# A change to a kernel

A Trainium2 kernel in Tile. Each change is traced through the code before it is run; then its result is given, and at the end why.

## The inputs

From the reference program:

~~~python
D_MODEL = 2048
BATCH = 1
SEQ = 512
DEPTH = 1
CHUNK = 64
Q_BLOCK = 128
EPS = 1e-6
A_HEADS = 8
A_HEAD_DIM = 64
A_V_DIM = 2 * A_HEAD_DIM
A_WIDTH = A_HEADS * A_V_DIM
QK_COLS = A_HEADS * 2 * A_HEAD_DIM
G_GROUPS = 8
G_CHUNK = 128
G_GROUP_DIM = 128
G_WIDTH = G_GROUPS * G_GROUP_DIM
N_BRANCHES = 2
IN_COLS = 2 * QK_COLS + A_WIDTH + 2 * G_WIDTH + N_BRANCHES * D_MODEL
SPLITS = [QK_COLS, 2 * QK_COLS, 2 * QK_COLS + A_WIDTH, 2 * QK_COLS + A_WIDTH + 2 * G_WIDTH]
P_HEADS = 8
P_NKEYS = 128
P_NEXPERTS = P_NKEYS * P_NKEYS
P_KEY_DIM = 256
P_HALF = P_KEY_DIM // 2
P_TOPK = 16
P_TOKEN_BLOCK = 128
kernel_name = "hybrid_diffattn_gmlp_peer_block"
_first_inputs = setup_inputs
_narrow_inputs = setup_inputs
~~~

The reference program's inputs, by name, type and shape:

~~~text
x: float32 [1, 512, 2048]
attn_norm: float32 [1, 2048]
w_in: float32 [1, 2048, 9216]
diff_lambda: float32 [1, 4, 64]
diff_subln: float32 [1, 128]
gmlp_norm: float32 [1, 1024]
gmlp_ws: float32 [1, 8, 128, 128]
gmlp_bs: float32 [1, 8, 128]
w_branch_a: float32 [1, 1024, 2048]
w_branch_b: float32 [1, 1024, 2048]
w_out: float32 [1, 2048, 2048]
ffn_norm: float32 [1, 2048]
peer_wq: float32 [1, 2048, 2048]
peer_subkeys: float32 [1, 2, 128, 128]
peer_u: float32 [1, 16384, 2048]
peer_v: float32 [1, 16384, 2048]
final_norm: float32 [2048]
~~~

## The kernel

This version passes the check below. Parts that the changes do not touch are left out, as marked.

~~~python
import math
from contextlib import ExitStack
import concourse.bass as bass
import concourse.tile as tile
from concourse import mybir
from concourse.masks import make_identity
F32 = mybir.dt.float32
BF16 = mybir.dt.bfloat16
F32R = mybir.dt.float32r
I32 = mybir.dt.int32
U32 = mybir.dt.uint32
AF = mybir.ActivationFunctionType
OP = mybir.AluOpType
AX = mybir.AxisListType
PSUM = bass.MemoryType.PSUM
DRAM = bass.MemoryType.DRAM
P = 128
D = 2048
T = 512
NT = T // P
KT = D // P
EPS = 1e-6
HEADS = 8
GROUPS = 8
TOPK = 16
NEXP = 16384
NE = NEXP // P
LAM_INIT = 0.8 - 0.6 * math.exp(0.0)
NEG = -3.0e38
NS = 1
TD = T - NS * P
SLOTS = HEADS * TOPK
VG = 8
GSTEP = 2
GCH = 16
NCH = TD // GCH
EARLY = 3
Q0, K0, Z0, G0 = 0, 8, 16, 24
V_NAT, Z_NAT, O_NAT = 0, 2, 4
def hybrid_block(ctx, tc, x, attn_norm, w_in, diff_lambda, diff_subln, gmlp_norm, wsT, gmlp_bs,
                 w_ab, w_nat, ffn_norm, w_q, skT, uT, u_emb, v_emb, v_tiles, final_norm, out):
    nc = tc.nc
    mm = nc.tensor.matmul
    const = ctx.enter_context(tc.tile_pool(name="const", bufs=1))
    dram = ctx.enter_context(tc.tile_pool(name="dram", bufs=1, space=DRAM))
    small = ctx.enter_context(tc.tile_pool(name="small", bufs=2))
    ident = const.tile([P, P], F32, name="ident")
    make_identity(nc, ident)
    mhalf = const.tile([P, 1], F32, name="mhalf")
    nc.gpsimd.memset(mhalf, -0.5)
    subln = const.tile([P, 1], F32, name="subln")
    nc.gpsimd.dma_start(subln, diff_subln)
    gmn = const.tile([P, GROUPS], F32, name="gmn")
    nc.gpsimd.dma_start(gmn, gmlp_norm)
    iota_i = const.tile([P, P], I32, name="iota_i")
    nc.gpsimd.iota(iota_i, pattern=[[1, P]], base=0, channel_multiplier=0)
    iota_f = const.tile([P, P], F32, name="iota_f")
    nc.vector.tensor_copy(iota_f, iota_i)
    x1_d = dram.tile([T, D], F32, name="x1_d")
    ga_d = dram.tile([NE // 2, P, 2, TD], F32, name="ga_d")
    g_d = dram.tile([NCH, P, NE, GCH], F32, name="g_d")
    def rsqrt(ss, n, scale, name, meanwhile=None):
        v = small.tile([P, n], F32, name=name + "v")
        y = small.tile([P, n], F32, name=name + "y")
        t = small.tile([P, n], F32, name=name + "t")
        nc.vector.tensor_scalar(v, ss, scale, EPS, op0=OP.mult, op1=OP.add)
        nc.gpsimd.tensor_tensor(y, v, mhalf.to_broadcast([P, n]), op=OP.pow)
        if meanwhile is not None:
            meanwhile()
        nc.vector.tensor_mul(t, y, y)
        nc.vector.tensor_mul(t, t, v)
        nc.vector.tensor_scalar(t, t, -0.5, 1.5, op0=OP.mult, op1=OP.add)
        nc.vector.tensor_mul(y, y, t)
        return y
    queued = mybir.DependencyInfo(mybir.DependencyClass.NoSync, mybir.DependencyReason.DATA)
    def split_low(low, full, high):
        return nc.vector.tensor_tensor(low, full, high.bitcast(F32), op=OP.subtract)
    def bcast_rows(ap, n):
        return bass.AP(tensor=ap.tensor, offset=ap.offset, ap=[[0, P], [1, n]])
    wp = ctx.enter_context(tc.tile_pool(name="wp", bufs=3))
    main = ExitStack()
    hp = main.enter_context(tc.tile_pool(name="hp", bufs=1, side="right"))
    pt_pool = main.enter_context(tc.tile_pool(name="pt", bufs=2, space=PSUM))
    pp_pool = main.enter_context(tc.tile_pool(name="pp", bufs=3, space=PSUM))
    def pp_tile(name="pp"):
        return pp_pool.tile([P, T], F32, tag="pp", name=name)
    def pt_tile(name="pt"):
        return pt_pool.tile([P, NT, P], F32, tag="pt", name=name)
    def load_split_ap(src, shape):
        raw = wp.tile(shape, F32, tag="raw", name="raw", bufs=4)
        nc.sync.dma_start(raw, src)
        hi = wp.tile(shape, F32R, tag="wh", name="wh")
        nc.scalar.copy(hi, raw)
        lo = wp.tile(shape, F32R, tag="wl", name="wl")
        split_low(lo, raw, hi)
        return hi, lo
    def load_split(src, half):
        return load_split_ap(src[half], [P, 8, P])
    def mm3(ps, hi, lo, xh, xl, k0, first, last, c0=0, c1=T):
        for k in range(8):
            mm(ps, hi[:, k, :], xh[:, k0 + k, c0:c1], start=first and k == 0, stop=False)
            mm(ps, hi[:, k, :], xl[:, k0 + k, c0:c1], start=False, stop=False)
            got = mm(ps, lo[:, k, :], xh[:, k0 + k, c0:c1], start=False, stop=last and k == 7)
        return got
    last_mm = [None]
    def project(src, xh, xl, name="pp", cuts=1):
        ps = pp_tile(name)
        ws = [load_split(src, half) for half in range(2)]
        n = T // cuts
        for c in range(0, T, n):
            for half in range(2):
                last_mm[0] = mm3(ps[:, c:c + n], *ws[half], xh, xl, 8 * half, half == 0, half == 1,
                                 c, c + n)
        return ps
    def project_rows(chunk, xh, xl, banks):
        for kk in range(KT // 2):
            hi, lo = load_split_ap(w_nat[chunk][kk], [P, 2, 512])
            for tb in range(NT):
                ts = slice(tb * P, (tb + 1) * P)
                for j in range(2):
                    k = 2 * kk + j
                    mm(banks[tb], xh[:, k, ts], hi[:, j, :], start=k == 0, stop=False)
                    mm(banks[tb], xh[:, k, ts], lo[:, j, :], start=False, stop=False)
                    mm(banks[tb], xl[:, k, ts], hi[:, j, :], start=False, stop=k == KT - 1)
    def transpose4(src, after=None):
        pt = pt_tile()
        for j in range(NT):
            got = nc.tensor.transpose(pt[:, j, :], src[:, j * P:(j + 1) * P], ident)
            if after is not None:
                tc.add_manual_dep(got.ins, after.ins.name, queued, reason="behind the next projection")
        return pt
    def row_scale(scr, src):
        ss = small.tile([P, 1], F32, name="ss")
        nc.scalar.activation(scr, src, AF.Square, accum_out=ss)
        return rsqrt(ss, 1, 1.0 / D, "nr")
    def square_sum(pool, ss, src):
        scr = pool.tile([P, 512], BF16, name="sqs")
        nc.scalar.activation(scr, src, AF.Square, accum_out=ss)
    def norm_columns(hn, src, r, gain, tb, xh, xl):
        for q in range(KT // 4):
            qs = slice(q * 512, (q + 1) * 512)
            nc.vector.scalar_tensor_tensor(hn[:, qs], src[:, qs], r, gain[:, qs],
                                           op0=OP.mult, op1=OP.mult)
            pt = transpose4(hn[:, qs])
            sl = (slice(None), slice(4 * q, 4 * q + 4), slice(tb * P, (tb + 1) * P))
            nc.scalar.copy(xh[sl], pt)
            split_low(xl[sl], pt, xh[sl])
    hH = hp.tile([P, KT, T], F32R, tag="hH", name="hH")
    hL = hp.tile([P, KT, T], F32R, tag="hL", name="hL")
    with tc.tile_pool(name="pre", bufs=2) as pre:
        gain = pre.tile([P, D], F32, name="gain", bufs=1)
        xs = [pre.tile([P, D], F32, name="xt", bufs=NT) for tb in range(NT)]
        nc.sync.dma_start(xs[0], x[0:P, :])
        nc.scalar.dma_start(gain, bcast_rows(attn_norm, D))
        for tb in range(1, NT):
            nc.sync.dma_start(xs[tb], x[tb * P:(tb + 1) * P, :])
        for tb in range(NT):
            hn = pre.tile([P, D], F32, name="hn")
# ... lines 159 to 161 left out
    def branch_tiles(i):
        abp = ab.enter_context(tc.tile_pool(name=f"abp{i}", bufs=1, side="right"))
        abH.append(abp.tile([P, 8, T], F32R, name=f"abH{i}"))
        abL.append(abp.tile([P, 8, T], F32R, name=f"abL{i}"))
    branch_tiles(0)
    with tc.tile_pool(name="att", bufs=2) as att, tc.tile_pool(name="att1", bufs=1) as att1, \
            tc.tile_pool(name="pS", bufs=1, space=PSUM) as pS_pool:
        dist_i = att1.tile([P, T], I32, name="dist_i")
        nc.gpsimd.iota(dist_i, pattern=[[-1, T]], base=T - P, channel_multiplier=1)
        dist = att1.tile([P, T], F32, name="dist")
# ... lines 172 to 174 left out
        dl = att1.tile([P, 4, 64], F32, name="dl")
        nc.gpsimd.dma_start(dl.rearrange("p a b -> p (a b)"), bcast_rows(diff_lambda, 256))
        lp = att1.tile([P, 2, 64], F32, name="lp")
        nc.vector.tensor_mul(lp, dl[:, 0::2, :], dl[:, 1::2, :])
        ls = att1.tile([P, 2], F32, name="ls")
        nc.vector.tensor_reduce(ls, lp, axis=AX.X, op=OP.add)
        le = att1.tile([P, 2], F32, name="le")
        nc.scalar.activation(le, ls, AF.Exp)
        nlam = att1.tile([P, 1], F32, name="nlam")
        nc.vector.tensor_sub(nlam, le[:, 1:2], le[:, 0:1])
        nc.vector.tensor_scalar(nlam, nlam, LAM_INIT, None, op0=OP.subtract)
        def attention_block(h, qb, qT, kT, vN, po):
# ... lines 187 to 190 left out
            pS = pS_pool.tile([P, 2, T], F32, tag="pS", name="pS")
# ... lines 192 to 195 left out
            s = att.tile([P, 2, T], F32, name="s")
# ... lines 197 to 199 left out
            nb = small.tile([P, 2], F32, name="nb")
            nc.vector.tensor_reduce(nb, s[:, :, :kv], axis=AX.X, op=OP.max)
            nc.vector.tensor_scalar(nb, nb, -0.125, None, op0=OP.mult)
            zs = small.tile([P, 2], F32, name="zs")
# ... lines 204 to 206 left out
            rz = small.tile([P, 2], F32, name="rz")
# ... lines 208 to 215 left out
            aT = att.tile([P, NT, P], F32, name="aT")
# ... lines 217 to 219 left out
        def attention_tail(h, po, after=None):
            o = att.tile([P, NT, P], F32, name="o")
            nc.scalar.copy(o, po)
            sq = att.tile([P, NT, P], F32, name="sq", bufs=1)
            nc.vector.tensor_mul(sq, o, o)
            ms = small.tile([P, NT], F32, name="ms")
# ... lines 226 to 229 left out
            oT = att.tile([P, T], F32, name="oT")
# ... lines 231 to 235 left out
        for h in range(HEADS):
            heads = []
            for base in (Q0, K0):
# ... lines 239 to 241 left out
                hi = att.tile([P, T], F32R, tag=f"h{base}", name=f"h{base}")
                nc.scalar.copy(hi, ps)
                lo = att.tile([P, T], F32R, tag=f"l{base}", name=f"l{base}")
# ... lines 245 to 247 left out
            if h % 4 == 0:
                vN = att1.tile([P, NT, 4 * P], F32, name="vN")
                pS = pS_pool.tile([P, 2, T], F32, tag="pS", name="pv")
                banks = [pp_tile("pv"), pp_tile("pv"), pS[:, 0, :], pS[:, 1, :]]
# ... lines 252 to 254 left out
            po = pS_pool.tile([P, NT, P], F32, tag="po", name="po")
# ... lines 256 to 260 left out
    with tc.tile_pool(name="gm", bufs=2, reuse_waits="tile") as gm, \
            tc.tile_pool(name="gm1", bufs=1, reuse_waits="tile") as gm1, \
            tc.tile_pool(name="pn", bufs=3, reuse_waits="tile", space=PSUM) as pn_pool:
        ws = gm1.tile([P, GROUPS, P], F32, name="ws")
# ... lines 265 to 267 left out
        bs = gm1.tile([P, GROUPS, P], F32, name="bs")
        nc.gpsimd.dma_start(bs.rearrange("p a b -> p (a b)"), bcast_rows(gmlp_bs, GROUPS * P))
        vv = gm1.tile([P, NT, GROUPS * P], F32, name="vv")
        ssq = gm1.tile([P, NT, 2], F32, name="vsq")
        for c in range(2):
            cs = slice(512 * c, 512 * c + 512)
            banks = [pp_tile("vv") if tb % 2 else pn_pool.tile([P, T], F32, name="pn") for tb in range(NT)]
# ... lines 275 to 278 left out
        ss = small.tile([P, NT], F32, name="vss")
        nc.vector.tensor_reduce(ss, ssq, axis=AX.X, op=OP.add)
# ... lines 281 to 283 left out
        for g in range(GROUPS):
            ps = project(w_in[Z0 + g], hH, hL, "uu")
            ut = gm.tile([P, T], F32, tag="zt", name="ut")
# ... lines 287 to 290 left out
            ob = gm.tile([P, NT, P], F32, name="ob")
# ... lines 292 to 299 left out
    mgp = mid.enter_context(tc.tile_pool(name="mgp", bufs=1, reuse_waits="tile"))
    mT = mgp.tile([P, KT, T], F32, name="mT")
    with tc.tile_pool(name="gt", bufs=2, reuse_waits="tile") as gt:
        for n in range(KT):
            for br in range(2):
                pg = project(w_in[G0 + KT * br + n], hH, hL, "gate")
                sg = gt.tile([P, T], F32, name="sg")
# ... lines 307 to 316 left out
    mH = hp.tile([P, KT, T], F32R, tag="hH", name="mH")
    mL = hp.tile([P, KT, T], F32R, tag="hL", name="mL")
# ... lines 319 to 322 left out
    sparse = ExitStack()
    spp = sparse.enter_context(tc.tile_pool(name="spp", bufs=1, reuse_waits="tile", side="right"))
    with tc.tile_pool(name="res", bufs=1, reuse_waits="tile") as res, \
            tc.tile_pool(name="res2", bufs=2, reuse_waits="tile") as res2, \
            tc.tile_pool(name="pn", bufs=3, reuse_waits="tile", space=PSUM) as pn_pool:
        x1 = res.tile([P, NT, D], F32, name="x1")
        ssq = res.tile([P, NT, 4], F32, name="ssq")
        nc.sync.dma_start(x1, x.rearrange("(b p) d -> p b d", p=P))
        gain = res.tile([P, D], F32, name="gain2")
        nc.gpsimd.dma_start(gain, bcast_rows(ffn_norm, D))
        for c in range(4):
            cs = slice(512 * c, 512 * c + 512)
            banks = [pp_tile("wo") if tb % 2 else pn_pool.tile([P, T], F32, name="pn") for tb in range(NT)]
# ... lines 336 to 339 left out
        ss = small.tile([P, NT], F32, name="x1s")
        nc.vector.tensor_reduce(ss, ssq, axis=AX.X, op=OP.add)
        rows = rsqrt(ss, NT, 1.0 / D, "xr")
        h2H = hp.tile([P, KT, T], F32R, tag="hH", name="h2H")
        h2L = hp.tile([P, KT, T], F32R, tag="hL", name="h2L")
        for tb in range(NT):
            nc.gpsimd.dma_start(x1_d[tb * P:(tb + 1) * P, :], x1[:, tb, :])
            hn = (spp if tb < NS else res2).tile([P, D], F32, name=f"hn2{tb < NS}")
# ... lines 348 to 350 left out
    keep = ctx.enter_context(tc.tile_pool(name="keep", bufs=1, reuse_waits="tile"))
    gat = ctx.enter_context(tc.tile_pool(name="gat", bufs=3, reuse_waits="tile"))
    slot_e = keep.tile([P, SLOTS], I32, name="slot_e")
    slot_g = keep.tile([P, SLOTS], F32, name="slot_g")
    slot_a = keep.tile([P, SLOTS], F32, name="slot_a")
    gap = ctx.enter_context(tc.tile_pool(name="gap", bufs=2, reuse_waits="tile"))
    gb_stack, rt = ExitStack(), ExitStack()
    gbp = gb_stack.enter_context(tc.tile_pool(name="gbp", bufs=2, reuse_waits="tile"))
    rtp = rt.enter_context(tc.tile_pool(name="rtp", bufs=1, reuse_waits="tile"))
    pg_pool = main.enter_context(tc.tile_pool(name="pg", bufs=3, reuse_waits="tile", space=PSUM))
    sk = rtp.tile([P, 2, P], F32, name="sk")
    nc.gpsimd.dma_start(sk, skT)
    score = [rtp.tile([P, 2 * HEADS, P], F32, name=f"score{tb}") for tb in range(EARLY, NT)]
    def lists(tb):
        k = tb % EARLY
        return (rtp.tile([P, 2 * HEADS, TOPK], F32, tag=f"tv{k}", name=f"tv{tb}"),
                rtp.tile([P, 2 * HEADS, TOPK], U32, tag=f"ti{k}", name=f"ti{tb}"),
                rtp.tile([P, HEADS, TOPK], F32, tag=f"cv{k}", name=f"cv{tb}"),
                rtp.tile([P, HEADS, TOPK], U32, tag=f"ci{k}", name=f"ci{tb}"))
    def top16(val, idx, src, scr):
        nc.vector.max(val[:, 0:8], src)
        nc.vector.max_index(idx[:, 0:8], val[:, 0:8], src)
        nc.vector.match_replace(scr, val[:, 0:8], src, NEG)
        nc.vector.max(val[:, 8:16], scr)
        nc.vector.max_index(idx[:, 8:16], val[:, 8:16], scr)
    def top_keys(tb, n, src):
        tv, ti = top[tb][:2]
        scr = rtp.tile([P, P], F32, name="tscr", bufs=2)
        top16(tv[:, n, :], ti[:, n, :], src, scr)
    def top_pairs(tb, h):
        tv, _, cv, ci = top[tb]
        cand = rtp.tile([P, TOPK, TOPK], F32, name="cand")
        nc.vector.tensor_tensor(
            cand, tv[:, 2 * h, :].unsqueeze(2).to_broadcast([P, TOPK, TOPK]),
            tv[:, 2 * h + 1, :].unsqueeze(1).to_broadcast([P, TOPK, TOPK]), op=OP.add)
        scr = rtp.tile([P, TOPK * TOPK], F32, name="cscr")
        top16(cv[:, h, :], ci[:, h, :], cand.rearrange("p a b -> p (a b)"), scr)
    feed = [(uT[i][half], [P, 8, P]) for i in range(NE) for half in range(2)]
    feed += [(v_tiles[g0 + e][q], [P, 2, 512])
             for g0 in range(0, NE // 2, VG // 2) for q in range(4) for e in range(VG // 2)]
    raws, halves = [], []
    def weights(k):
        while len(raws) < min(k + 7, len(feed)):
            src, shape = feed[len(raws)]
            raws.append(wp.tile(shape, F32, tag="raw", name="raw", bufs=4))
            nc.sync.dma_start(raws[-1], src)
            if len(halves) < min(k + 3, len(raws)):
                split_next()
        while len(halves) < min(k + 3, len(raws)):
            split_next()
        return halves[k][:2]
    def split_next():
        src, shape = raws[len(halves)], feed[len(halves)][1]
        hi = wp.tile(shape, F32R, tag="wh", name="wh")
        nc.scalar.copy(hi, src)
        lo = wp.tile(shape, F32R, tag="wl", name="wl")
        halves.append((hi, lo, split_low(lo, src, hi)))
    top = {tb: lists(tb) for tb in range(EARLY)}
    for n in range(2 * HEADS):
        ps = project(w_q[n], h2H, h2L, "wq", 2 if n == 0 else 1)
        qt = rtp.tile([P, T], F32, name="qt", bufs=2)
        nc.scalar.copy(qt, ps)
        pt = pt_tile("psc")
        for tb in range(NT):
            mm(pt[:, tb, :], qt[:, tb * P:(tb + 1) * P], sk[:, n % 2, :], start=True, stop=True)
        for tb in range(EARLY, NT):
# ... lines 417 to 419 left out
        for tb in range(EARLY):
# ... lines 421 to 423 left out
    state = {}
    def route(tb):
# ... lines 426 to 434 left out
        gate = slot_g.rearrange("p (h k) -> p h k", h=HEADS) if tb < NS else \
            rtp.tile([P, HEADS, TOPK], F32, name="gate")
# ... lines 437 to 439 left out
        gs = small.tile([P, HEADS], F32, name="gs")
        nc.vector.tensor_reduce(gs, gate, axis=AX.X, op=OP.add)
        nc.vector.reciprocal(gs, gs)
        nc.vector.tensor_mul(gate, gate, gs.unsqueeze(2).to_broadcast([P, HEADS, TOPK]))
        tif = rtp.tile([P, 2 * HEADS, TOPK], F32, name="tif")
# ... lines 445 to 448 left out
        for p in range(2):
            ru = rtp.tile([P, P], U32, name="ru")
# ... lines 451 to 454 left out
            rf = rtp.tile([P, HEADS, TOPK], F32, name="rf")
            nc.vector.tensor_copy(rf.rearrange("p a b -> p (a b)"), ru)
            sel = rtp.tile([P, HEADS, TOPK], F32, name=f"sel{p}")
            for hh in range(0, HEADS, 2):
                hs = slice(hh, hh + 2)
                oh = rtp.tile([P, 2, TOPK, TOPK], F32, name="oh")
# ... lines 461 to 470 left out
        if tb < NS:
            ef = rtp.tile([P, SLOTS], F32, name="ef")
            nc.vector.scalar_tensor_tensor(ef, cols[0], float(P), cols[1], op0=OP.mult, op1=OP.add)
            nc.vector.tensor_copy(slot_e, ef)
            state[tb] = True
            return
        pt = pt_tile("prt")
        for j, t in enumerate(cols + [gate.rearrange("p a b -> p (a b)")]):
            nc.tensor.transpose(pt[:, j, :], t, ident)
        idx = gbp.tile([P, 2, P], F32, name="idx")
        nc.vector.tensor_copy(idx, pt[:, 0:2, :])
        high = gbp.tile([P, P], F32R, name="high")
        nc.scalar.copy(high, pt[:, 2, :])
        low = gbp.tile([P, P], F32R, name="low")
        split_low(low, pt[:, 2, :], high)
        yield 1.0
        state[tb] = (idx, high.bitcast(F32), low.bitcast(F32))
    built = []
    def gate_ones(td):
        idx, high, low = state[NS + td // P]
        ts = slice(td % P, td % P + GSTEP)
        hot = []
        for p in range(2):
            o = gbp.tile([P, GSTEP, P], BF16 if p else F32R, name=f"o{p}", bufs=3 - p)
            nc.vector.tensor_tensor(
                o, iota_f.unsqueeze(1).to_broadcast([P, GSTEP, P]),
                idx[:, p, ts].unsqueeze(2).to_broadcast([P, GSTEP, P]), op=OP.is_equal)
            hot.append(o)
        return {"td": td, "parts": (high[:, ts], low[:, ts]), "hot": hot}
    def gate_scale(g):
        g["og"] = gbp.tile([P, GSTEP, 2, P], F32R, name="og")
        for j in range(GSTEP):
            for i in range(2):
                nc.scalar.mul(g["og"][:, j, i, :], g["hot"][1][:, j, :], g["parts"][i][:, j:j + 1])
    def gate_matmul(g):
        g["pg"] = pg_pool.tile([P, GSTEP, 2 * P], F32, name="pgt")
        for j in range(GSTEP):
            mm(g["pg"][:, j, :], g["hot"][0][:, j, :], g["og"][:, j, :, :].rearrange("p a b -> p (a b)"),
               start=True, stop=True)
    def gate_high(g):
        at = g["td"] % GCH
        if at == 0:
            built.append(gbp.tile([P, NE, GCH], F32, tag="gs", name="gs", bufs=2))
        g["to"] = built[-1][:, :, at:at + GSTEP].rearrange("p a t -> p t a")
        nc.scalar.copy(g["to"], g["pg"][:, :, :P])
    def gate_low(g):
        nc.vector.tensor_tensor(g["to"], g["to"], g["pg"][:, :, P:], op=OP.add)
    def gates():
        line = [None] * 4
        td, full = 0, None
        while td < TD or any(line) or full is not None:
            if full is not None:
                nc.scalar.dma_start(g_d[full], built[full])
                full = None
            if line[3]:
                gate_low(line[3])
                if line[3]["td"] % GCH == GCH - GSTEP:
                    full = line[3]["td"] // GCH
            if line[2]:
                gate_high(line[2])
            if line[1]:
                gate_matmul(line[1])
            if line[0]:
                gate_scale(line[0])
            now = None
            if td < TD and NS + td // P in state:
                now = gate_ones(td)
                td += GSTEP
            line = [now] + line[:3]
            yield
    def routes():
        for tb in range(NT):
            yield from route(tb)
    paced = mybir.DependencyInfo(mybir.DependencyClass.Sync, mybir.DependencyReason.DATA)
    def spread(i, first, last, total):
        return max(0, min(total, (i + 1 - first) * total // (last - first)))
    def gather(table, s):
        g = gat.tile([P, D], F32, tag="gat", name="gat")
        got = nc.gpsimd.indirect_dma_start(
            out=g, out_offset=None, in_=table,
            in_offset=bass.IndirectOffsetOnAxis(ap=slot_e[:, s:s + 1], axis=0))
        tc.add_manual_dep(got.ins, halves[-1][2].ins.name, paced,
                          reason="row sets spread over the dense products")
        return g
    rgen, ggen = routes(), gates()
    credit, fetched, dotted, rows = 0.0, 0, 0, {}
    ordered = ExitStack()
    ordered.enter_context(tc.manual_schedule())
    def finish(i, ps):
        ga = gap.tile([P, TD], F32, name="ga")
        nc.scalar.activation(ga, ps, AF.Gelu)
        nc.scalar.dma_start(ga_d[i // 2][:, i % 2, :], ga)
    nb, NG = NT - NS, NE // VG
    gas, gms, As, pools = {}, {}, {}, {}
    def load_ga(u):
        if u < 4 * NG:
            gas[u] = pools["vp"].tile([P, 2, TD], F32, name="vga", bufs=4)
            nc.sync.dma_start(gas[u], ga_d[u])
    def load_g(grp):
        if grp < NG:
            gms[grp] = pools["vp"].tile([P, NCH, VG, GCH], F32, name="vg", bufs=2)
            nc.sync.dma_start(
                gms[grp], g_d[:, :, grp * VG:(grp + 1) * VG, :].rearrange("c p e t -> p c e t"))
    def gated(u):
        if u < 4 * NG:
            for j in range(2):
                av = gas[u][:, j, :].rearrange("p (c t) -> p c t", c=NCH)
                nc.gpsimd.tensor_tensor(av, av, gms[u // 4][:, :, 2 * (u % 4) + j, :], op=OP.mult)
    def split_gated(u):
        if u < 4 * NG:
            grp, e0 = u // 4, 2 * (u % 4)
            pool = pools["accp" if grp % 2 else "vp"]
            for j in range(2):
                aH = pool.tile([P, TD], F32R, tag=f"aH{e0 + j}", name="aH", bufs=1)
                nc.scalar.copy(aH, gas[u][:, j, :])
                aL = pool.tile([P, TD], F32R, tag=f"aL{e0 + j}", name="aL", bufs=1)
                split_low(aL, gas[u][:, j, :], aH)
                As[grp, e0 + j] = aH, aL
    def open_pool(name, side, bufs=1):
        pools[name] = ctx.enter_context(
            tc.tile_pool(name=name, bufs=bufs, side=side, reuse_waits="tile"))
    before = None
    for i in range(NE):
        ps = pp_tile("pa")[:, :TD]
        for half in range(2):
            hi, lo = weights(2 * i + half)
            mm3(ps, hi, lo, h2H, h2L, 8 * half, half == 0, half == 1, NS * P)
# ... lines 598 to 600 left out
            if dotted < spread(step - 5, 16, 2 * NE - 5, SLOTS):
                g = rows.pop(dotted)
                nc.vector.scalar_tensor_tensor(g, g, 1.0, h2n, op0=OP.mult, op1=OP.mult,
                                               accum_out=slot_a[:, dotted:dotted + 1])
                dotted += 1
            if fetched < spread(step, 16, 2 * NE - 5, SLOTS):
# ... lines 607 to 610 left out
            if half == 1 and rgen is not None:
                credit += 0.0 if i < 2 else 3.4 if i < 11 else 1.1
                while credit > 0 and rgen is not None:
# ... lines 614 to 617 left out
                    else:
# ... lines 619 to 635 left out
        before = i, ps
    finish(*before)
    assert (0, VG - 1) in As and dotted == fetched == SLOTS
# ... lines 639 to 641 left out
    accp = pools["accp"]
    with tc.tile_pool(name="pv", bufs=6, space=PSUM, reuse_waits="tile") as pv_pool:
        sums = accp.tile([P, nb, 4], F32, name="sums")
        def settle(u, pv):
            q = u % 4
            cs = slice(512 * q, 512 * q + 512)
            for tb in range(nb):
                nc.vector.tensor_add(acc[:, tb, cs], acc[:, tb, cs], pv[tb])
                if u >= 4 * NG - 4:
                    square_sum(accp, sums[:, tb, q:q + 1], acc[:, tb, cs])
            if 4 * NG - 4 <= u < 4 * NG - 1:
                final_gain(cs)
        def final_gain(cs):
            for tb in range(nb):
                nc.vector.tensor_mul(acc[:, tb, cs], acc[:, tb, cs], fgain[:, cs])
        acc = accp.tile([P, nb, D], F32, name="acc")
        acc0 = accp.tile([P, D], F32, name="acc0")
        fgain = accp.tile([P, D], F32, name="fgain")
        nc.scalar.activation(slot_a, slot_a, AF.Gelu)
        nc.vector.tensor_mul(slot_a, slot_a, slot_g)
        fetched, added, k, before = 0, 0, 2 * NE, None
        def add_row():
            g = rows.pop(added)
            nc.vector.scalar_tensor_tensor(acc0, g, slot_a[:, added:added + 1], acc0,
                                           op0=OP.mult, op1=OP.add)
        units = 4 * NG
        for u in range(units):
            grp, q = divmod(u, 4)
            pv = [pv_pool.tile([P, 512], F32, name="pvt") for _ in range(nb)]
            for w in range(VG // 2):
                hi, lo = weights(k)
                k += 1
                for tb in range(nb):
                    ts = slice(tb * P, (tb + 1) * P)
                    for j in range(2):
                        aH, aL = As[grp, 2 * w + j]
                        opens, ends = w == 0 and j == 0, w == VG // 2 - 1 and j == 1
                        mm(pv[tb], aH[:, ts], hi[:, j, :], start=opens, stop=False)
                        mm(pv[tb], aH[:, ts], lo[:, j, :], start=False, stop=False)
                        mm(pv[tb], aL[:, ts], hi[:, j, :], start=False, stop=ends)
                if w == 0:
                    if q == 0:
                        load_g(grp + 2)
                    gated(u + 4)
                elif w == 1:
                    split_gated(u + 4)
                    load_ga(u + 8)
                if w == (2 if u > 1 else 3) and before is not None:
                    settle(*before)
                if u == 0:
                    cs = slice(512 * w, 512 * w + 512)
                    nc.scalar.dma_start(acc[:, :, cs],
                                        x1_d[NS * P:, cs].rearrange("(b p) d -> p b d", p=P))
                if u == 1 and w == 0:
                    nc.scalar.dma_start(acc0, x1_d[:P, :])
                if u == 4 and w == 0:
                    nc.scalar.dma_start(fgain, bcast_rows(final_norm, D))
                if u > 1 and added < fetched and (w % 2 == 1 or w == 0 and u % 4 == 0):
                    add_row()
                    added += 1
                    if added == SLOTS:
                        scr = gat.tile([P, D], F32, tag="gat", name="gat")
                        r0 = row_scale(scr, acc0)
                elif added == SLOTS and r0 is not None:
                    nc.vector.scalar_tensor_tensor(scr, acc0, r0, fgain, op0=OP.mult, op1=OP.mult)
                    nc.scalar.dma_start(out[:P, :], scr)
                    r0 = None
                if (u, w) > (1, 0) and fetched < SLOTS and fetched - added < 3:
                    rows[fetched] = gather(v_emb, fetched)
                    fetched += 1
            before = u, pv
        assert added == fetched == SLOTS, (added, fetched)
        settle(*before)
        ss = small.tile([P, nb], F32, name="fs")
        nc.vector.tensor_reduce(ss, sums, axis=AX.X, op=OP.add)
        r = rsqrt(ss, nb, 1.0 / D, "fr", lambda: final_gain(slice(1536, D)))
        for tb in range(nb):
            y = gat.tile([P, D], F32, tag="gat", name="gat")
            for half in range(2):
                cs = slice(1024 * half, 1024 * half + 1024)
                if half:
                    nc.scalar.mul(y[:, cs], acc[:, tb, cs], r[:, tb:tb + 1])
                else:
                    nc.vector.tensor_scalar(y[:, cs], acc[:, tb, cs], r[:, tb:tb + 1], None, op0=OP.mult)
                (nc.scalar if half else nc.sync).dma_start(
                    out[(NS + tb) * P:(NS + tb + 1) * P, cs], y[:, cs])
        ordered.close()
_ARGS = ["x", "attn_norm", "w_in", "diff_lambda", "diff_subln", "gmlp_norm", "wsT", "gmlp_bs", "w_ab",
         "w_nat", "ffn_norm", "w_q", "skT", "uT", "u_emb", "v_emb", "v_tiles",
         "final_norm"]
def _layout(inputs):
    import numpy as np
    a = {k: np.asarray(v) for k, v in inputs.items()}
    def tiles(w):
        k, n = w.shape
        return w.reshape(k // 1024, 8, P, n // P, P).transpose(3, 0, 2, 1, 4)
    def rows(w):
        k, n = w.shape
        return w.reshape(k // 256, 2, P, n // 512, 512).transpose(3, 0, 2, 1, 4)
    w = a["w_in"][0]
    got = {
# ... lines 743 to 758 left out
        "v_tiles": a["peer_v"][0].reshape(P, NE // 2, 2, 4, 512).transpose(1, 3, 0, 2, 4),
# ... lines 760 to 762 left out
def kernel(**inputs):
# ... lines 764 to 767 left out
    for name, a in _layout(inputs).items():
        arrays[f"in_{name}"] = a
        aps.append(nc.dram_tensor(f"in_{name}", a.shape, mybir.dt.from_np(a.dtype),
                                  kind="ExternalInput").ap())
    out = nc.dram_tensor("out_y", (T, D), F32, kind="ExternalOutput").ap()
# ... lines 773 to 777 left out
~~~

## The check

Each version is built for the chip and then run in the instruction-level simulator with its race detector on. The run must end, and the outputs must be finite and agree with the reference within bounds. A version can fail by a data race, a semaphore race, a deadlock, NaN or inf, wrong values, a read of memory that it has not written, or a refusal by the build. The simulator fills memory that was never written with NaN and refuses most reads of bytes that still belong to an earlier tile. Tile gives a tile its slot at its first write; tiles of one tag take their slots in the order in which the code first writes them, while other ready work may be reordered; a deadlock over slots is found when the kernel is built.

## Change 1, to the kernel above

~~~diff
--- before.py
+++ after.py
@@ -28,8 +28,13 @@
 LAM_INIT = 0.8 - 0.6 * math.exp(0.0)
 NEG = -3.0e38
 NS = 1
-TD = T - NS * P
+XT = 32
+XJ = P // XT
+T0 = NS * P + XT
+TD = T - T0
 SLOTS = HEADS * TOPK
+XS = SLOTS // XJ
+SETS = SLOTS + XS
 VG = 8
 GSTEP = 2
 GCH = 16
@@ -56,7 +61,14 @@
     nc.gpsimd.iota(iota_i, pattern=[[1, P]], base=0, channel_multiplier=0)
     iota_f = const.tile([P, P], F32, name="iota_f")
     nc.vector.tensor_copy(iota_f, iota_i)
+    fold = const.tile([P, P], F32, name="fold")
+    nc.vector.tensor_add(fold[:, :XT], ident[:, :XT], ident[:, XT:2 * XT])
+    for j in range(2, XJ):
+        nc.vector.tensor_add(fold[:, :XT], fold[:, :XT], ident[:, j * XT:(j + 1) * XT])
+    for j in range(1, XJ):
+        nc.vector.tensor_copy(fold[:, j * XT:(j + 1) * XT], fold[:, :XT])
     x1_d = dram.tile([T, D], F32, name="x1_d")
+    h2x_d = dram.tile([XT, D], F32, name="h2x_d")
     ga_d = dram.tile([NE // 2, P, 2, TD], F32, name="ga_d")
     g_d = dram.tile([NCH, P, NE, GCH], F32, name="g_d")
     def rsqrt(ss, n, scale, name, meanwhile=None):
@@ -348,11 +360,19 @@
             if tb < NS:
                 h2n = hn
             norm_columns(hn, x1[:, tb, :], rows[:, tb:tb + 1], gain, tb, h2H, h2L)
+            if tb == NS:
+                nc.gpsimd.dma_start(h2x_d, hn[:XT, :])
     keep = ctx.enter_context(tc.tile_pool(name="keep", bufs=1, reuse_waits="tile"))
     gat = ctx.enter_context(tc.tile_pool(name="gat", bufs=3, reuse_waits="tile"))
     slot_e = keep.tile([P, SLOTS], I32, name="slot_e")
     slot_g = keep.tile([P, SLOTS], F32, name="slot_g")
     slot_a = keep.tile([P, SLOTS], F32, name="slot_a")
+    xslot_e = keep.tile([P, XS], I32, name="xslot_e")
+    xslot_g = keep.tile([P, XS], F32, name="xslot_g")
+    xslot_a = keep.tile([P, XS], F32, name="xslot_a")
+    def slot(what, s):
+        t, x = {"e": (slot_e, xslot_e), "a": (slot_a, xslot_a)}[what]
+        return t[:, s:s + 1] if s < SLOTS else x[:, s - SLOTS:s - SLOTS + 1]
     gap = ctx.enter_context(tc.tile_pool(name="gap", bufs=2, reuse_waits="tile"))
     gb_stack, rt = ExitStack(), ExitStack()
     gbp = gb_stack.enter_context(tc.tile_pool(name="gbp", bufs=2, reuse_waits="tile"))
@@ -386,8 +406,7 @@
         scr = rtp.tile([P, TOPK * TOPK], F32, name="cscr")
         top16(cv[:, h, :], ci[:, h, :], cand.rearrange("p a b -> p (a b)"), scr)
     feed = [(uT[i][half], [P, 8, P]) for i in range(NE) for half in range(2)]
-    feed += [(v_tiles[g0 + e][q], [P, 2, 512])
-             for g0 in range(0, NE // 2, VG // 2) for q in range(4) for e in range(VG // 2)]
+    feed += [(v_tiles[grp][n], [P, 8, P]) for grp in range(NE // VG) for n in range(KT)]
     raws, halves = [], []
     def weights(k):
         while len(raws) < min(k + 7, len(feed)):
@@ -468,12 +487,21 @@
                 nc.vector.tensor_reduce(sel[:, hs].rearrange("p h k -> p (h k)"), ohf, axis=AX.X, op=OP.add)
                 yield 1.8
             cols.append(sel.rearrange("p h k -> p (h k)"))
-        if tb < NS:
+        if tb <= NS:
             ef = rtp.tile([P, SLOTS], F32, name="ef")
             nc.vector.scalar_tensor_tensor(ef, cols[0], float(P), cols[1], op0=OP.mult, op1=OP.add)
+        if tb < NS:
             nc.vector.tensor_copy(slot_e, ef)
             state[tb] = True
             return
+        if tb == NS:
+            ei = rtp.tile([XT, SLOTS], I32, name="ei")
+            nc.vector.tensor_copy(ei, ef[:XT, :])
+            gf = gate.rearrange("p a b -> p (a b)")
+            for j in range(XJ):
+                js, ps = slice(j * XS, (j + 1) * XS), slice(j * XT, (j + 1) * XT)
+                nc.scalar.dma_start(xslot_e[ps, :], ei[:, js])
+                nc.scalar.dma_start(xslot_g[ps, :], gf[:XT, js])
         pt = pt_tile("prt")
         for j, t in enumerate(cols + [gate.rearrange("p a b -> p (a b)")]):
             nc.tensor.transpose(pt[:, j, :], t, ident)
@@ -487,8 +515,8 @@
         state[tb] = (idx, high.bitcast(F32), low.bitcast(F32))
     built = []
     def gate_ones(td):
-        idx, high, low = state[NS + td // P]
-        ts = slice(td % P, td % P + GSTEP)
+        idx, high, low = state[(T0 + td) // P]
+        ts = slice((T0 + td) % P, (T0 + td) % P + GSTEP)
         hot = []
         for p in range(2):
             o = gbp.tile([P, GSTEP, P], BF16 if p else F32R, name=f"o{p}", bufs=3 - p)
@@ -503,40 +531,35 @@
             for i in range(2):
                 nc.scalar.mul(g["og"][:, j, i, :], g["hot"][1][:, j, :], g["parts"][i][:, j:j + 1])
     def gate_matmul(g):
-        g["pg"] = pg_pool.tile([P, GSTEP, 2 * P], F32, name="pgt")
+        g["pg"] = pg_pool.tile([P, GSTEP, P], F32, name="pgt")
         for j in range(GSTEP):
-            mm(g["pg"][:, j, :], g["hot"][0][:, j, :], g["og"][:, j, :, :].rearrange("p a b -> p (a b)"),
-               start=True, stop=True)
-    def gate_high(g):
+            for i in range(2):
+                mm(g["pg"][:, j, :], g["hot"][0][:, j, :], g["og"][:, j, i, :], start=i == 0, stop=i == 1)
+    def gate_out(g):
         at = g["td"] % GCH
         if at == 0:
             built.append(gbp.tile([P, NE, GCH], F32, tag="gs", name="gs", bufs=2))
-        g["to"] = built[-1][:, :, at:at + GSTEP].rearrange("p a t -> p t a")
-        nc.scalar.copy(g["to"], g["pg"][:, :, :P])
-    def gate_low(g):
-        nc.vector.tensor_tensor(g["to"], g["to"], g["pg"][:, :, P:], op=OP.add)
+        nc.scalar.copy(built[-1][:, :, at:at + GSTEP].rearrange("p a t -> p t a"), g["pg"])
     def gates():
-        line = [None] * 4
+        line = [None] * 3
         td, full = 0, None
         while td < TD or any(line) or full is not None:
             if full is not None:
                 nc.scalar.dma_start(g_d[full], built[full])
                 full = None
-            if line[3]:
-                gate_low(line[3])
-                if line[3]["td"] % GCH == GCH - GSTEP:
-                    full = line[3]["td"] // GCH
             if line[2]:
-                gate_high(line[2])
+                gate_out(line[2])
+                if line[2]["td"] % GCH == GCH - GSTEP:
+                    full = line[2]["td"] // GCH
             if line[1]:
                 gate_matmul(line[1])
             if line[0]:
                 gate_scale(line[0])
             now = None
-            if td < TD and NS + td // P in state:
+            if td < TD and (T0 + td) // P in state:
                 now = gate_ones(td)
                 td += GSTEP
-            line = [now] + line[:3]
+            line = [now] + line[:2]
             yield
     def routes():
         for tb in range(NT):
@@ -548,7 +571,7 @@
         g = gat.tile([P, D], F32, tag="gat", name="gat")
         got = nc.gpsimd.indirect_dma_start(
             out=g, out_offset=None, in_=table,
-            in_offset=bass.IndirectOffsetOnAxis(ap=slot_e[:, s:s + 1], axis=0))
+            in_offset=bass.IndirectOffsetOnAxis(ap=slot("e", s), axis=0))
         tc.add_manual_dep(got.ins, halves[-1][2].ins.name, paced,
                           reason="row sets spread over the dense products")
         return g
@@ -560,7 +583,9 @@
         ga = gap.tile([P, TD], F32, name="ga")
         nc.scalar.activation(ga, ps, AF.Gelu)
         nc.scalar.dma_start(ga_d[i // 2][:, i % 2, :], ga)
-    nb, NG = NT - NS, NE // VG
+    NG = NE // VG
+    blocks = [(a, min(TD, a + P - (T0 + a) % P)) for a in [0] + [c for c in range(1, TD) if (T0 + c) % P == 0]]
+    nb = len(blocks)
     gas, gms, As, pools = {}, {}, {}, {}
     def load_ga(u):
         if u < 4 * NG:
@@ -594,16 +619,16 @@
         ps = pp_tile("pa")[:, :TD]
         for half in range(2):
             hi, lo = weights(2 * i + half)
-            mm3(ps, hi, lo, h2H, h2L, 8 * half, half == 0, half == 1, NS * P)
+            mm3(ps, hi, lo, h2H, h2L, 8 * half, half == 0, half == 1, T0)
             step = 2 * i + half
             if ggen is not None and next(ggen, "end") == "end":
                 ggen = None
-            if dotted < spread(step - 5, 16, 2 * NE - 5, SLOTS):
+            if dotted < spread(step - 5, 16, 2 * NE - 5, SETS):
                 g = rows.pop(dotted)
-                nc.vector.scalar_tensor_tensor(g, g, 1.0, h2n, op0=OP.mult, op1=OP.mult,
-                                               accum_out=slot_a[:, dotted:dotted + 1])
+                nc.vector.scalar_tensor_tensor(g, g, 1.0, h2n if dotted < SLOTS else h2x,
+                                               op0=OP.mult, op1=OP.mult, accum_out=slot("a", dotted))
                 dotted += 1
-            if fetched < spread(step, 16, 2 * NE - 5, SLOTS):
+            if fetched < spread(step, 16, 2 * NE - 5, SETS):
                 rows[fetched] = gather(u_emb, fetched)
                 fetched += 1
             if half == 0 and before is not None:
@@ -615,6 +640,10 @@
                     if cost is None:
                         rgen = None
                         rt.close()
+                        h2x = sparse.enter_context(tc.tile_pool(
+                            name="xp", bufs=1, side="right", reuse_waits="tile")).tile([P, D], F32, name="h2x")
+                        for j in range(XJ):
+                            nc.scalar.dma_start(h2x[j * XT:(j + 1) * XT, :], h2x_d)
                     else:
                         credit -= cost
             if "vp" not in pools and rgen is None and ggen is None:
@@ -635,96 +664,128 @@
                     load_g(1)
         before = i, ps
     finish(*before)
-    assert (0, VG - 1) in As and dotted == fetched == SLOTS
+    assert (0, VG - 1) in As and dotted == fetched == SETS
     sparse.close()
     main.close()
     open_pool("accp", "right")
     accp = pools["accp"]
-    with tc.tile_pool(name="pv", bufs=6, space=PSUM, reuse_waits="tile") as pv_pool:
+    with tc.tile_pool(name="pv", bufs=4, space=PSUM, reuse_waits="tile") as pv_pool, \
+            tc.tile_pool(name="py", bufs=4, space=PSUM, reuse_waits="tile") as py_pool:
+        accT = accp.tile([P, KT, TD], F32, name="accT")
+        acc0 = accp.tile([P, D], F32, name="acc0")
+        accx = accp.tile([P, D], F32, name="accx")
+        fgain = accp.tile([P, D], F32, name="fgain")
         sums = accp.tile([P, nb, 4], F32, name="sums")
-        def settle(u, pv):
-            q = u % 4
+        for a, g in ((slot_a, slot_g), (xslot_a, xslot_g)):
+            nc.scalar.activation(a, a, AF.Gelu)
+            nc.vector.tensor_mul(a, a, g)
+        fetched, added, k, before = 0, 0, 2 * NE, None
+        last = KT * (NG - 1)
+        ys, yps = [], {}
+        def settle(step, pv):
+            grp, n = divmod(step, KT)
+            if grp == 0:
+                nc.scalar.copy(accT[:, n, :], pv)
+            else:
+                nc.vector.tensor_add(accT[:, n, :], accT[:, n, :], pv)
+        def turn(n):
+            q = n // 4
+            if n % 4 == 0:
+                for b in range(nb):
+                    yps[b] = py_pool.tile([P, 4, P], F32, name="yps")
+            for b, (c0, c1) in enumerate(blocks):
+                nc.tensor.transpose(yps[b][:c1 - c0, n % 4, :], accT[:, n, c0:c1], ident)
+        def gather_out(q):
             cs = slice(512 * q, 512 * q + 512)
-            for tb in range(nb):
-                nc.vector.tensor_add(acc[:, tb, cs], acc[:, tb, cs], pv[tb])
-                if u >= 4 * NG - 4:
-                    square_sum(accp, sums[:, tb, q:q + 1], acc[:, tb, cs])
-            if 4 * NG - 4 <= u < 4 * NG - 1:
+            for b, (c0, c1) in enumerate(blocks):
+                y = ys[b][:c1 - c0, cs]
+                nc.vector.tensor_add(y, y, yps[b][:c1 - c0].rearrange("p a b -> p (a b)"))
+                scr = accp.tile([P, 512], BF16, name="sqs", bufs=2)
+                nc.scalar.activation(scr[:c1 - c0], y, AF.Square, accum_out=sums[:c1 - c0, b, q:q + 1])
+            if q < 3:
                 final_gain(cs)
         def final_gain(cs):
-            for tb in range(nb):
-                nc.vector.tensor_mul(acc[:, tb, cs], acc[:, tb, cs], fgain[:, cs])
-        acc = accp.tile([P, nb, D], F32, name="acc")
-        acc0 = accp.tile([P, D], F32, name="acc0")
-        fgain = accp.tile([P, D], F32, name="fgain")
-        nc.scalar.activation(slot_a, slot_a, AF.Gelu)
-        nc.vector.tensor_mul(slot_a, slot_a, slot_g)
-        fetched, added, k, before = 0, 0, 2 * NE, None
-        def add_row():
-            g = rows.pop(added)
-            nc.vector.scalar_tensor_tensor(acc0, g, slot_a[:, added:added + 1], acc0,
-                                           op0=OP.mult, op1=OP.add)
-        units = 4 * NG
-        for u in range(units):
-            grp, q = divmod(u, 4)
-            pv = [pv_pool.tile([P, 512], F32, name="pvt") for _ in range(nb)]
-            for w in range(VG // 2):
-                hi, lo = weights(k)
-                k += 1
-                for tb in range(nb):
-                    ts = slice(tb * P, (tb + 1) * P)
-                    for j in range(2):
-                        aH, aL = As[grp, 2 * w + j]
-                        opens, ends = w == 0 and j == 0, w == VG // 2 - 1 and j == 1
-                        mm(pv[tb], aH[:, ts], hi[:, j, :], start=opens, stop=False)
-                        mm(pv[tb], aH[:, ts], lo[:, j, :], start=False, stop=False)
-                        mm(pv[tb], aL[:, ts], hi[:, j, :], start=False, stop=ends)
-                if w == 0:
-                    if q == 0:
-                        load_g(grp + 2)
-                    gated(u + 4)
-                elif w == 1:
-                    split_gated(u + 4)
-                    load_ga(u + 8)
-                if w == (2 if u > 1 else 3) and before is not None:
-                    settle(*before)
-                if u == 0:
-                    cs = slice(512 * w, 512 * w + 512)
-                    nc.scalar.dma_start(acc[:, :, cs],
-                                        x1_d[NS * P:, cs].rearrange("(b p) d -> p b d", p=P))
-                if u == 1 and w == 0:
-                    nc.scalar.dma_start(acc0, x1_d[:P, :])
-                if u == 4 and w == 0:
-                    nc.scalar.dma_start(fgain, bcast_rows(final_norm, D))
-                if u > 1 and added < fetched and (w % 2 == 1 or w == 0 and u % 4 == 0):
-                    add_row()
-                    added += 1
-                    if added == SLOTS:
-                        scr = gat.tile([P, D], F32, tag="gat", name="gat")
-                        r0 = row_scale(scr, acc0)
-                elif added == SLOTS and r0 is not None:
-                    nc.vector.scalar_tensor_tensor(scr, acc0, r0, fgain, op0=OP.mult, op1=OP.mult)
-                    nc.scalar.dma_start(out[:P, :], scr)
-                    r0 = None
-                if (u, w) > (1, 0) and fetched < SLOTS and fetched - added < 3:
-                    rows[fetched] = gather(v_emb, fetched)
-                    fetched += 1
-            before = u, pv
-        assert added == fetched == SLOTS, (added, fetched)
+            for b, (c0, c1) in enumerate(blocks):
+                nc.vector.tensor_mul(ys[b][:c1 - c0, cs], ys[b][:c1 - c0, cs], fgain[:c1 - c0, cs])
+        def add_row(s):
+            g = rows.pop(s)
+            acc = acc0 if s < SLOTS else accx
+            nc.vector.scalar_tensor_tensor(acc, g, slot("a", s), acc, op0=OP.mult, op1=OP.add)
+        def finish_rows(acc, t0, n):
+            scr = gat.tile([P, D], F32, tag="gat", name="gat")
+            r = row_scale(scr, acc)
+            nc.vector.scalar_tensor_tensor(scr, acc, r, fgain, op0=OP.mult, op1=OP.mult)
+            nc.scalar.dma_start(out[t0:t0 + n, :], scr[:n, :])
+        def fold_rows():
+            for q in range(4):
+                cs = slice(512 * q, 512 * q + 512)
+                ps = py_pool.tile([P, 4, P], F32, name="yps").rearrange("p a b -> p (a b)")
+                mm(ps, fold, accx[:, cs], start=True, stop=True)
+                nc.scalar.copy(accx[:, cs], ps)
+        for step in range(KT * NG):
+            grp, n = divmod(step, KT)
+            u, w = divmod(step, 4)
+            hi, lo = weights(k)
+            k += 1
+            pv = pv_pool.tile([P, TD], F32, name="pvt")
+            for j in range(VG):
+                aH, aL = As[grp, j]
+                mm(pv, hi[:, j, :], aH, start=j == 0, stop=False)
+                mm(pv, hi[:, j, :], aL, start=False, stop=False)
+                mm(pv, lo[:, j, :], aH, start=False, stop=j == VG - 1)
+            if w == 0:
+                if n == 0:
+                    load_g(grp + 2)
+                gated(u + 4)
+            elif w == 1:
+                split_gated(u + 4)
+                load_ga(u + 8)
+            if before is not None:
+                settle(*before)
+                if before[0] >= last:
+                    turn(before[0] - last)
+                    if before[0] % 4 == 3:
+                        gather_out((before[0] - last) // 4)
+            before = step, pv
+            if step == 1:
+                nc.scalar.dma_start(acc0, x1_d[:P, :])
+                nc.gpsimd.memset(accx, 0.0)
+                nc.scalar.dma_start(accx[:XT, :], x1_d[P:T0, :])
+            if step == 8:
+                nc.scalar.dma_start(fgain, bcast_rows(final_norm, D))
+            if added < spread(step - 4, 4, last - 14, SETS):
+                add_row(added)
+                added += 1
+                if added == SLOTS:
+                    finish_rows(acc0, 0, P)
+                if added == SETS:
+                    fold_rows()
+                    finish_rows(accx, P, XT)
+            if fetched < spread(step, 4, last - 14, SETS):
+                rows[fetched] = gather(v_emb, fetched)
+                fetched += 1
+            if step == last:
+                for b, (c0, c1) in enumerate(blocks):
+                    ys.append(gat.tile([P, D], F32, tag="gat", name="gat"))
+                    nc.scalar.dma_start(ys[b][:c1 - c0, :], x1_d[T0 + c0:T0 + c1, :])
+        assert added == fetched == SETS, (added, fetched)
         settle(*before)
+        turn(KT - 1)
+        gather_out(3)
         ss = small.tile([P, nb], F32, name="fs")
         nc.vector.tensor_reduce(ss, sums, axis=AX.X, op=OP.add)
         r = rsqrt(ss, nb, 1.0 / D, "fr", lambda: final_gain(slice(1536, D)))
-        for tb in range(nb):
-            y = gat.tile([P, D], F32, tag="gat", name="gat")
+        for b, (c0, c1) in enumerate(blocks):
+            y = ys[b]
             for half in range(2):
                 cs = slice(1024 * half, 1024 * half + 1024)
                 if half:
-                    nc.scalar.mul(y[:, cs], acc[:, tb, cs], r[:, tb:tb + 1])
+                    nc.scalar.mul(y[:c1 - c0, cs], y[:c1 - c0, cs], r[:c1 - c0, b:b + 1])
                 else:
-                    nc.vector.tensor_scalar(y[:, cs], acc[:, tb, cs], r[:, tb:tb + 1], None, op0=OP.mult)
+                    nc.vector.tensor_scalar(y[:c1 - c0, cs], y[:c1 - c0, cs], r[:c1 - c0, b:b + 1], None,
+                                            op0=OP.mult)
                 (nc.scalar if half else nc.sync).dma_start(
-                    out[(NS + tb) * P:(NS + tb + 1) * P, cs], y[:, cs])
+                    out[T0 + c0:T0 + c1, cs], y[:c1 - c0, cs])
         ordered.close()
 _ARGS = ["x", "attn_norm", "w_in", "diff_lambda", "diff_subln", "gmlp_norm", "wsT", "gmlp_bs", "w_ab",
          "w_nat", "ffn_norm", "w_q", "skT", "uT", "u_emb", "v_emb", "v_tiles",
@@ -756,7 +817,7 @@
         "uT": a["peer_u"][0].reshape(P, NE, 2, 8, P).transpose(1, 2, 4, 3, 0),
         "u_emb": a["peer_u"][0],
         "v_emb": a["peer_v"][0],
-        "v_tiles": a["peer_v"][0].reshape(P, NE // 2, 2, 4, 512).transpose(1, 3, 0, 2, 4),
+        "v_tiles": a["peer_v"][0].reshape(P, NE // VG, VG, KT, P).transpose(1, 3, 0, 2, 4),
         "final_norm": a["final_norm"].reshape(1, D),
     }
     return {k: np.ascontiguousarray(got[k]) for k in _ARGS}
~~~

### Trace

1. Hunks in order.
- Constants: `XT=32`, `XJ=4`, `T0=160`, `TD=352`, `XS=32`, `SETS=160`; `NCH=22`.
- New `fold` (const) and `h2x_d` (DRAM, [32, 2048]); `ga_d` and `g_d` shrink.
- `hn[:XT]` of block 1 is stored to `h2x_d`.
- `xslot_e/g/a` ([128, 32]) in `keep`, plus the selector `slot`.
- `feed` takes `v_tiles[grp][n]` as [P, 8, P].
- `route`: `ef` for blocks 0 and 1, `ei`, and eight small DMAs into `xslot_e/g`.
- Gates: token offset `T0`, a PSUM tile [P, 2, 128], the high and low parts added in PSUM, a line of three stages.
- `gather`, the dense loop's counters (`SETS`), and `h2x` in a new right-side pool `xp`.
- Value phase rewritten: `accT`, `accx`, `pv` (4 banks), `py` (4 banks), `blocks`, `ys`, `sums`, `turn`, `gather_out`, `fold_rows`.
- `_layout`: `v_tiles` becomes a transpose of (P, 16, 8, 16, 128).

2. Constants. `TD = 512-160 = 352`; 352/16 = 22 exactly, and 352 fp32 is 1408 B, below a 2 KiB bank. `blocks`: the starts are 0 and each c with (160+c)%128 == 0, which gives 96 and 224. The ends are min(352, 0+128-32) = 96, 224 and 352. So `blocks = [(0,96),(96,224),(224,352)]` and `nb = 3`. The first block has only 96 rows.

3. `fold`: columns 0..31 are the sum of four identity slices, then copied three times, so `fold[k,m] = 1` when k%32 == m%32. All 128 columns are written before `mm(ps, fold, accx[:, cs], ...)`. Group sums come out on every partition, of which `finish_rows(accx, P, XT)` stores the first 32.

4. Are the extra slots written under the right layout? `xslot_e[ps, :] <- ei[:, js]` places slot j*32+s of token 128+t on partition 32j+t. `h2x[j*XT:(j+1)*XT, :] <- h2x_d` repeats the 32 rows alike. The four j values cover all 128 partitions of `xslot_e`, `xslot_g` and `h2x`. `xslot_a` gets its columns from `accum_out=slot("a", dotted)` for 128..159. `gate` is normalised before `gf` is read. Each byte has a writer.

5. Gates. For td=0 the token is 160: `state[1]`, columns 32..33. For td=96: `state[2]`, column 0. For td=350: token 510, `state[3]`, column 126. In PSUM, j=0 runs `start` then accumulates, and only then j=1 starts. The Trainium skill's PSUM page says that a start clears the bank's written bits but not its data, so the finished j=0 sums survive. `gate_out` copies after both. The stage with td%16 == 14 marks `full`, and the DMA goes on the next trip.

6. `gat` has three slots. In the dense loop, fetched after a step is (step-15)*160//235 and dotted is (step-20)*160//235. Five steps are 3.40 sets, so up to four row sets can be outstanding, where the earlier rate (2.72) gave at most three. Does the fourth gather deadlock? Pool waits for a dot product that DVE issues one step later; that dot needs its own, earlier gather and the DVE queue ahead of it. The code already has this shape: `weights(1)` issues an eighth `raw` while raws 3 to 6 fill all four buffers, and the freeing split is written after it, inside `manual_schedule`. So a first write ahead of the freeing reader is not in itself a cycle. A cycle would need ACT or DVE to wait, before that dot, on a Pool `gated` queued behind the gather. The calls that decide it are in left-out lines 619 to 635, so this stays a risk without a finding.

7. Value phase, `gat` again: fetched is (step-3)*160//222, added is (step-7)*160//222. Four steps are 2.88 sets, so at most three are live. `added == 128` falls at step 185: fetched is then 130, two rows are live, and `scr` takes the third slot. Row 130 is gathered after it and can take the slot of `scr` once that is stored, which depends only on earlier work. `added == 160` falls at step 229, all fetched by 225. At step 240 the three `ys` tiles take the slots once the rows and `scr` are done. No wait points backwards.

8. Products. `v_tiles[grp][n][p, j, :]` is peer_v row p*128+8*grp+j, columns 128n.., and `As[grp, j]` carries the same expert. Contraction is over p, giving pv as [128 columns of D, 352 tokens]. `As[1, 6..7]` are split at step 13, before step 16. Group 0 copies into `accT`, the rest add, so no column is read before it is written. Four `pv` and four `py` banks make eight.

9. `turn`: for n=0 at step 241 (`before[0]=240`) three `yps` tiles are opened and `accT[:, 0, c0:c1]` is transposed to `yps[b][:c1-c0, 0, :]`. `gather_out(0)` follows n=3 and frees them before n=4. It reads only `:c1-c0`, all of it written; `ys[b][:c1-c0]` comes from `x1_d`. The last quarter runs after the loop. One PSUM input per vector add is legal.

10. `accp` space: accT 22528, acc0, accx and fgain 24576, aH/aL 16*1408 = 22528, sqs 2048, and the small `sums`: about 70 KiB. It opens on the right after `sparse.close()` and `main.close()` return 65536 B of hH/hL plus h2n and h2x (16384 B). It fits, and the bytes that it takes held earlier tiles.

11. `sums = accp.tile([P, nb, 4], F32, name="sums")`. Its only writer is `accum_out=sums[:c1 - c0, b, q:q + 1]`. For b=1 and b=2 that is 128 partitions; for b=0 it is `sums[:96, 0, q]` for q=0..3. No memset of `sums` is in the new text, and the tile is created, written and read only in printed lines. Which bytes does the reader take? `nc.vector.tensor_reduce(ss, sums, axis=AX.X, op=OP.add)` reads all 128 partitions of all three blocks. So `sums[96:128, 0, 0:4]`, 32 partitions by 16 bytes, is read without ever being written in this tile.

12. Could the result hide it? `r[:c1 - c0, b:b + 1]` uses only rows 0..95 of block 0, so the outputs would stay finite. The read itself still happens, on every schedule. The bytes lie in right-side space taken over from closed pools, so they still belong to an earlier tile, or hold the NaN fill if nothing covered them. In the earlier version `square_sum(accp, sums[:, tb, q:q+1], ...)` wrote all 128 partitions, so the partial block is new.

13. The same question for the other partial tiles: `scr[:c1-c0]` (sqs), `ys`, `yps` and `fgain[:c1-c0]` are read only over what was written. `accx` is memset in full before its first 32 rows are loaded. Only `sums` is read whole.

14. Ranking. The read of `sums[96:128, 0, :]` is certain and comes near the end of the kernel. The four-outstanding gathers of step 6 come earlier but rest on unseen lines. No wrong index, bank conflict or illegal operand was found. The forecast is a refused read of memory that this tile never wrote, at the final `tensor_reduce`.

Verdict before the run: it reads memory that it has not written, or goes out of bounds (chance of passing: 6 in 100).

### Result

The version read memory that it had not written, or went out of bounds.

~~~text
RuntimeError: Attempt to read data for sbuf tensor sums_22318 (id: 3011) accessed memory that's potentially conflicting with
  - h2L_8304 (line 356, 
~~~

## Trying a fix

Step 11 found it: `sums_22318` is read by the final `tensor_reduce`, and its unwritten `sums[96:128, 0, 0:4]` still belongs to `h2L_8304`; the message is cut after `line 356`. A repair that writes those bytes must do so before the reduce, ahead of every `accum_out`. No second such read shows.

~~~diff
--- before.py
+++ after.py
@@ -751,4 +751,5 @@
                 nc.scalar.dma_start(acc0, x1_d[:P, :])
                 nc.gpsimd.memset(accx, 0.0)
+                nc.gpsimd.memset(sums, 0.0)
                 nc.scalar.dma_start(accx[:XT, :], x1_d[P:T0, :])
             if step == 8:
~~~

The memset gives all 128 partitions of `sums` a first write at step 1, long before the first `accum_out` at step 244. It waits for the same kind of releases as the memset of `accx` beside it, and adds no bytes. Rows 96 to 127 of block 0 become a finite value nobody stores. What remains is a wrong value or a race that the refused read hid near the end. Chance of passing: 84 in 100.

The patched version passed the check.

The run confirms the cause, and the check found no second fault behind it; the patched version was not run on a chip. The memset cures the fault: the bytes that the reduction takes now have a writer. It gives up no part of the change and adds one small Pool write. No stored output takes rows 96 to 127 of block 0, so the memset gives the read defined bytes and changes no output. Zeroing `sums[:, 0, :]` alone at the same place would cover the gap too; that was not tried. The text before the run asked too much of a repair: only a write that overlaps bytes of an `accum_out` must come ahead of it. A write of `sums[96:128, 0, :]` alone could stand anywhere before the reduce.

## Why change 1 failed

The deciding rule, that most reads of bytes still belonging to an earlier tile are refused, comes from the stated check. Before the change every block had 128 rows, so the partial writes together filled the tile.

A chip would likely not be harmed (not run). The Trainium skill's VectorE page calls the 128 partition lanes independent, the printed arithmetic on `ss` stays within a partition, and the output takes only `r[:c1 - c0, b:b + 1]`.

The trace in hindsight. Step 11 decided it, and step 12 rightly expected that the partial output slices would not prevent the refusal. The recounts of steps 7 and 10 hold: 71680 B is 70 KiB, and `added == 128` falls at step 185 with fetched at 130.

Step 6 left open whether four outstanding gathers on three `gat` slots can lock, resting on left-out lines. The patched version issues the same gathers and completed, which settles that doubt for the build and the simulator.

To carry over. When a change makes one block of a tiled loop shorter than 128 rows, compare, for each tile the blocks share, the partitions its writers cover with those that any later reader takes.
